# A change to a kernel

A Trainium2 kernel in Tile for eight cores. Each change is traced through the code before it is run; then its result is given, and at the end why.

## The inputs

From the reference program:

~~~python
D_MODEL = 1024
BATCH = 1
SEQ = 2048
DEPTH = 1
GRID_W = 64
CTX_LEN = 256
D_MIX = D_MODEL
D_CONF = D_MIX // 4
D_SC = D_MIX // 4
GLA_HEADS = 4
GLA_DK = D_MIX // 4 // GLA_HEADS
GLA_DV = D_MIX // 2 // GLA_HEADS
GLA_RANK = 16
GLA_TAU = 16.0
GLA_CHUNK = 32
CONF_K = 31
SC_K = 3
N_EXPERTS = 16
EC_FACTOR = 2
D_EXPERT = D_MODEL
EPS = 1e-6
CONF_IN = 2 * D_CONF
GLA_QK = GLA_HEADS * GLA_DK
GLA_V = GLA_HEADS * GLA_DV
SC_IN = 3 * D_SC
OFF_Q = CONF_IN
OFF_K = OFF_Q + GLA_QK
OFF_V = OFF_K + GLA_QK
OFF_AF = OFF_V + GLA_V
OFF_AB = OFF_AF + GLA_RANK
OFF_R = OFF_AB + GLA_RANK
OFF_SC = OFF_R + GLA_V
D_IN = OFF_SC + SC_IN
SPLITS = [OFF_Q, OFF_K, OFF_V, OFF_AF, OFF_AB, OFF_R, OFF_SC]
kernel_name = 'hybrid_conformer_gla_shortconv_ec_moe_dit'
~~~

The reference program's inputs, by name, type and shape, before any split over the cores:

~~~text
x: bfloat16 [1, 2048, 1024]
c: bfloat16 [1, 1024]
ctx: bfloat16 [1, 256, 1024]
c_ctx: bfloat16 [1024]
ada_w: bfloat16 [1, 1024, 6144]
ada_b: bfloat16 [1, 6144]
norm1_w: bfloat16 [1, 1024]
norm2_w: bfloat16 [1, 1024]
w_in: bfloat16 [1, 1024, 2848]
conf_dw_w: bfloat16 [1, 31, 256]
conf_dw_b: bfloat16 [1, 256]
conf_ln_w: bfloat16 [1, 256]
conf_ln_b: bfloat16 [1, 256]
gla_wa_f: bfloat16 [1, 16, 256]
gla_ba_f: bfloat16 [1, 256]
gla_wa_b: bfloat16 [1, 16, 256]
gla_ba_b: bfloat16 [1, 256]
gla_gn_w: bfloat16 [1, 512]
sc_w: bfloat16 [1, 3, 256]
sc_b: bfloat16 [1, 256]
w_out: bfloat16 [1, 1024, 1024]
router_w: bfloat16 [1, 1024, 16]
exp_w1: bfloat16 [1, 16, 1024, 1024]
exp_w3: bfloat16 [1, 16, 1024, 1024]
exp_w2: bfloat16 [1, 16, 1024, 1024]
final_norm_w: bfloat16 [1024]
~~~

## The kernel

This version passes the check below. Parts that the changes do not touch are left out, as marked.

~~~python
import numpy as np
import ml_dtypes
import concourse.bass as bass
from concourse import mybir
from concourse.libnrt import PhysicalAddress, get_dma_mask_from_physical, logical_to_physical_core_id
BF = mybir.dt.bfloat16
F16 = mybir.dt.float16
F32 = mybir.dt.float32
I32 = mybir.dt.int32
U32 = mybir.dt.uint32
A = mybir.AluOpType
AF = mybir.ActivationFunctionType
AX = mybir.AxisListType
P = 128
D = 1024
KT = 8
SEQ = 2048
TOK = 256
CAP = 256
WIN = 64
HW = WIN // 16
OVF = CAP - WIN
EPS = 1e-6
GROUPS = [list(range(8))]
O_Q, O_K, O_V, O_AF, O_R, O_SC, D_IN = 512, 768, 1024, 1536, 1568, 2080, 2848
def input_shard_spec():
    ax = ("core_a", "core_b", "hbm")
    return {
        "ada_w": (None, None, ax),
        "exp_w1": (None, ax, None, None),
        "exp_w3": (None, ax, None, None),
        "exp_w2": (None, ax, None, None),
    }
def _pid_table():
    rows = np.zeros((8, 170), np.float32)
    for r in range(8):
# ... lines 37 to 57 left out
    return rows
def _mask34():
    m = np.zeros((8, 96), np.float32)
    for r in range(8):
        f, b = float(r < 4), float(r >= 4)
        m[r, 0:16] = f
        m[r, 16:32] = b
        m[r, 32] = f
        m[r, 33] = b
        m[r, 64:96] = m[r, 0:32]
    return m
def kernel(tc, ins, outs):
    nc = tc.nc
    V, S, G, T, SY = nc.vector, nc.scalar, nc.gpsimd, nc.tensor, nc.sync
# ... lines 72 to 74 left out
    eye = np.eye(P, dtype=np.float32)
# ... lines 76 to 79 left out
    cb = np.concatenate([eye, wd, trl, blk, np.tile(np.arange(256)[None, :], (P, 1))], 1).astype(bf)
# ... lines 81 to 105 left out
    modr = nc.dram_tensor("modr", [24, P], F32)
    h2_all = nc.dram_tensor("h2_all", [SEQ, D], F16)
    ysend = [nc.dram_tensor("ysend%d" % e, [8 * WIN, D if e == 0 else D // 2], BF) for e in range(3)]
    ovf = [nc.dram_tensor("ovf%d" % e, [8 * OVF, D], BF) for e in range(2)]
    ovr = [nc.dram_tensor("ovr%d" % e, [8 * OVF, D], BF) for e in range(2)]
    def allgather(dst, src, pattern, local=False):
        with tc.collective(replica_groups=GROUPS, shared_outs=[dst], sems=1) as cc:
            (rv,) = cc.sems
            inc = cc.remote_dma_broadcast_einops(dst, src, remote_sem=rv, repeat=pattern)
            cc.wait_inc(rv, inc, acquire=[dst])
    def alltoall(dst, src, pattern):
        with tc.collective(replica_groups=GROUPS, shared_outs=[dst], sems=1) as cc:
            (rv,) = cc.sems
            inc = cc.remote_dma_broadcast_einops(dst, src, remote_sem=rv, rearrange=pattern)
            cc.wait_inc(rv, inc, acquire=[dst])
    with tc.sbuf_pool(name="const", bufs=1) as cp, tc.sbuf_pool(name="big", bufs=1) as wp, \
            tc.sbuf_pool(name="keep", bufs=1) as kp:
        cbt = cp.tile([P, 4 * P + 256], BF, name="cbt")
# ... lines 124 to 128 left out
        par = cp.tile([P, P], BF, name="par")
        par2 = cp.tile([P, P], BF, name="par2")
        pidt = cp.tile([P, 170], F32, name="pidt")
        ltm = cp.tile([P, 2 * P], I32, name="ltm")
        cft = cp.tile([P, 8], F32, name="cft")
        selt = cp.tile([6, P + 2], BF, name="selt")
        tvt = cp.tile([P, 16, 3], BF, name="tvt")
        d0t = cp.tile([P, 64], F32, name="d0t")
        ones2 = cp.tile([P, 256], BF, name="ones2")
        ones = ones2[:, 0:P]
        onef = cp.tile([P, P], F32, name="onef")
        eps = cp.tile([P, 1], F32, name="eps")
        one1 = cp.tile([P, 1], F32, name="one1")
        epso = cp.tile([P, 1], F32, name="epso")
        zrow = cp.tile([P, D], BF, name="zrow")
        dum = cp.tile([P, 1], F32, name="dum")
        M5b = kp.tile([P, D], F32, name="M5b")
        FNb = kp.tile([P, D], BF, name="FNb")
        rw = kp.tile([P, KT, 16], BF, name="rw")
        with tc.sbuf_pool(name="mix", bufs=1) as mp, tc.psum_pool(name="ps1", bufs=1) as pp:
            def ps():
                return pp.tile([P, 512], F32, name="mm", tag="mm", bufs=4)
            def pstr(dt=F16):
                return pp.tile([P, 1024], dt, name="tr", tag="tr", bufs=2)
            tc_ms = tc.manual_schedule(engines={mybir.EngineType.PE, mybir.EngineType.Activation, mybir.EngineType.DVE, mybir.EngineType.SP, mybir.EngineType.Pool})
            tc_ms.__enter__()
            adat = wp.tile([P, KT, 768], BF, name="adat", offset=49152)
            xt = mp.tile([P, 2, D], BF, name="xt", tag="t_sc")
            xh = mp.tile([2, D], BF, name="xh", tag="t_xh")
            cx = mp.tile([P, 2, D], BF, name="cx", tag="t_cx")
            xsrc = ins["x"][0]
            winA = wp.tile([P, KT, 1056], BF, name="winA", offset=0)
# ... lines 161 to 182 left out
            wap = mp.tile([96, 4, P], BF, name="wap")
            wac = mp.tile([96, 64], BF, name="wac")
            wac2 = mp.tile([96, 2, 64], BF, name="wac2")
            m34 = mp.tile([96, 1], F32, name="m34")
            aT = mp.tile([96, 512], F16, name="aT")
            Pp = mp.tile([P, 5, 257], F32, name="Pp")
# ... lines 189 to 203 left out
            parT = cp.tile([P, P], F32, name="parT")
            idf16 = cp.tile([P, P], F16, name="idf16")
            idf32 = cp.tile([P, P], F32, name="idf32")
            ss = mp.tile([P, 5], F32, name="ss")
# ... lines 208 to 211 left out
            sT = mp.tile([P, 16], F32, name="sT")
            S.activation(out=sT[:], in_=parT[:, 0:16], func=AF.Silu)
            S.preload_act_table_set("natural_log_exp_and_others")
            shl = mp.tile([P, 4, 8], BF, name="shl")
# ... lines 216 to 226 left out
            msb = mp.tile([P, 6, 2], F32, name="msb")
            mtmp = mp.tile([P, 6, 2], F32, name="mtmp")
# ... lines 229 to 231 left out
            mall = cp.tile([P, 8, 6, 2], F32, name="mall")
            allgather(mall[:], msb[:], "R p q c -> S p R q c")
            winC = wp.tile([P, KT, 512], BF, name="winC", offset=16896)
            winR = wp.tile([P, KT, 512], BF, name="winR", offset=25088)
            winS = wp.tile([P, KT, 768], BF, name="winS", offset=33280)
            wck = mp.tile([P, KT, 2, 64], BF, name="wck", tag="t_wck")
            wcv = mp.tile([P, KT, P], BF, name="wcv", tag="t_wcv")
# ... lines 239 to 262 left out
            xT = kp.tile([P, KT, 258], BF, name="xT", tag="xT")
            rs = mp.tile([P, 5], F32, name="rs")
            junk = wp.tile([P, D], BF, name="junk", offset=71680)
            junk2 = wp.tile([P, D], BF, name="junk2", offset=73728)
# ... lines 267 to 270 left out
            S.activation(out=rs[:, 0:3], in_=rs[:, 0:3], func=AF.Exp, scale=-0.5)
            def xtrans(k2):
                t = pstr(BF)
                for u in range(2):
                    k = 2 * k2 + u
                    for i in range(2):
                        T.transpose(t[:, u * 258 + i * P:u * 258 + (i + 1) * P], xt[:, i, k * P:(k + 1) * P], ident)
                    T.transpose(t[:, u * 258 + 256:u * 258 + 258], xh[0:2, k * P:(k + 1) * P], ident[0:2, 0:2])
                o_ = xT[:, 2 * k2:2 * k2 + 2, :].rearrange("p a n -> p (a n)")
                if k2 < 2:
                    S.activation(out=o_, in_=t[:, 0:516], func=AF.Copy)
                else:
                    V.tensor_copy(o_, t[:, 0:516])
# ... lines 284 to 291 left out
            dgr = wp.tile([P, 2, 3, P], BF, name="dgr", offset=65536 + 4096)
# ... lines 293 to 296 left out
            rsb = mp.tile([P, 1024], F32, name="rsb", tag="tB")
# ... lines 298 to 305 left out
            ssc = mp.tile([P, 2], F32, name="ssc")
            S.activation(out=junk[:], in_=cx[:, 0, :], func=AF.Square, accum_out=ssc[:, 0:1])
            xrt = mp.tile([P, KT * 258], F32, name="xr", tag="tX")
            xr = xrt[:].rearrange("p (k n) -> p k n", k=KT)
            def xrm(E, k2):
                E.tensor_tensor(out=xr[:, 2 * k2:2 * k2 + 2, :], in0=xT[:, 2 * k2:2 * k2 + 2, :], in1=rsb[:, 0:258].unsqueeze(1).to_broadcast([P, 2, 258]), op=A.mult)
            xrm(G, 1)
            xrm(V, 0)
            mod = cp.tile([P, 48, 2], F32, name="mod")
            V.tensor_tensor(out=mod[:], in0=mall[:].rearrange("p r q c -> p (r q) c"),
                            in1=parT[:, 32:80].unsqueeze(2).to_broadcast([P, 48, 2]), op=A.add)
            g1 = cp.tile([P, 8, 2], F32, name="g1")
            V.scalar_tensor_tensor(out=g1[:], in0=mod[:, 8:16, :], scalar=1.0,
                                   in1=parT[:, 16:24].unsqueeze(2).to_broadcast([P, 8, 2]), op0=A.add, op1=A.mult)
            xrm(G, 3)
            xrm(V, 2)
            cxn = wp.tile([P, 2, D], F16, name="cxn", offset=65536)
# ... lines 323 to 325 left out
            hT = mp.tile([P, 2, KT, 258], F16, name="hT")
            hcT = mp.tile([P, KT, 256], F16, name="hcT", tag="t_hc")
            hxt = mp.tile([P, 1024], F32, name="hxt", tag="tC")
            for k in range(KT):
                hx = hxt[:, (k % 3) * 260:(k % 3) * 260 + 258]
                S.activation(out=hx, in_=xr[:, k, :], func=AF.Identity, scale=g1[:, k, 0:1], bias=mod[:, k, 0:1])
                if k == 2:
# ... lines 333 to 335 left out
                V.tensor_copy(hT[:, 0, k, :], hx)
                V.tensor_tensor(out=hT[:, 1, k, :], in0=hx, in1=hT[:, 0, k, :], op=A.subtract)
            for i in range(2):
                G.tensor_scalar(out=cxn[:, i, :], in0=cx[:, i, :], scalar1=ssc[:, i:i + 1], scalar2=None, op0=A.mult)
            def proj(o_, w_, cols, n=256):
                for k in range(2 * KT):
                    T.matmul(o_, lhsT=w_[:, k // 2, cols], rhs=hT[:, k % 2, k // 2, 0:n], start=(k == 0), stop=(k == 2 * KT - 1))
            pa = ps()
            proj(pa[0:32, 0:256], winA, slice(O_AF - O_Q, O_AF - O_Q + 32))
            pq0 = ps()
            for i in range(2):
                proj(pq0[:, i * 256:(i + 1) * 256], winA, slice(256 * i, 256 * i + P))
            V.tensor_copy(aT[0:32, 0:256], pa[0:32, 0:256])
            V.tensor_tensor(out=aT[64:96, 0:256], in0=pa[0:32, 0:256], in1=aT[0:32, 0:256], op=A.subtract)
            lea = wp.tile([P, 5, 256], F32, name="lea", offset=57088)
            pz4 = pp.tile([P, 4, 256], F32, name="pz4", tag="oT", bufs=1)
            for dp in range(4):
                T.matmul(pz4[:, dp, :], lhsT=wap[:, dp, :], rhs=aT[:, 0:256], start=True, stop=True)
            qf = mp.tile([P, 2, 256], F32, name="qf")
            kf = mp.tile([P, 2, 256], F32, name="kf")
            qk16 = mp.tile([P, 2, 2, 256], F16, name="qk16")
            q16, k16 = qk16[:, 0, :, :], qk16[:, 1, :, :]
            def qkout(pr, pq_, pk_):
                S.activation(out=qf[:, pr, :], in_=pq_, func=AF.Copy, scale=0.125 / 64)
                S.activation(out=kf[:, pr, :], in_=pk_, func=AF.Copy)
                V.tensor_copy(qk16[:, 0, pr, :], qf[:, pr, :])
                V.tensor_copy(qk16[:, 1, pr, :], kf[:, pr, :])
# ... lines 363 to 367 left out
            for k4 in range(2):
# ... lines 369 to 372 left out
                ctt.append(t)
            def scan(dp, zsrc):
                V.scalar_tensor_tensor(out=lea[:, dp, :], in0=zsrc, scalar=0.0, in1=lea[:, dp, :], op0=A.min, op1=A.subtract)
                lr = lea[:, dp, ::-1] if dp in (2, 3) else lea[:, dp, :]
                V.tensor_tensor_scan(out=Pp[:, dp, 1:257], data0=ones2[:], data1=lr, initial=0.0, op0=A.mult, op1=A.add)
# ... lines 378 to 380 left out
            dT = mp.tile([P, 4, 256], F32, name="dT", tag="tA")
# ... lines 382 to 384 left out
            pq1 = ps()
            proj(pq1[:, 0:256], winA, slice(P, 2 * P))
            proj(pq1[:, 256:512], winA, slice(256 + P, 256 + 2 * P))
            vt = mp.tile([P, 2, 512], F16, name="vt")
            pvs = []
            def vproj(tt):
                pv = ps()
                for k in range(2 * KT):
                    T.matmul(pv[:], lhsT=hT[:, k % 2, k // 2, tt * P:(tt + 1) * P], rhs=winA[:, k // 2, O_V - O_Q:O_V - O_Q + 512], start=(k == 0), stop=(k == 2 * KT - 1))
                pvs.append(pv)
# ... lines 395 to 399 left out
            par2T = cp.tile([P, 80], F32, name="par2T")
# ... lines 401 to 403 left out
            cdg = [wp.tile([P, 31, P], BF, name="cdg%d" % ct, offset=(86016, 49152)[ct]) for ct in range(2)]
            cwt = mp.tile([P, 2, 31], F32, name="cwt")
            G.memset(zrow[:], 0.0)
            zp = mp.tile([P, 2, 4, 94], F16, name="zp")
# ... lines 408 to 412 left out
            gsb = mp.tile([P, 4], F32, name="gsb")
            V.tensor_copy(gsb[:], Pp[:, 0:4, 256])
            gall = mp.tile([P, 8, 4], F32, name="gall")
# ... lines 416 to 427 left out
            Pm = Pp[:, 0:4, 1:257]
            def dmul(out_f, k_f, e_f, out_b, k_b, e_b):
                V.tensor_tensor(out=out_f, in0=k_f, in1=e_f, op=A.mult)
                V.tensor_tensor(out=out_b, in0=k_b, in1=e_b, op=A.mult)
            kk = mp.tile([P, 4, 640], F16, name="kk")
            ek = wp.tile([P, 4, 640], F16, name="ek", offset=65536)
            eo = wp.tile([P, 4, 448], F16, name="eo", offset=65536 + 5120)
            S.activation(out=ek[:, :, 384:640], in_=dT[:], func=AF.Exp, scale=-1.0 / 16)
            ec1 = wp.tile([P, 256], F32, name="ec1", offset=62208)
# ... lines 437 to 439 left out
            ec2 = wp.tile([P, 256], F32, name="ec2", offset=63232)
# ... lines 441 to 450 left out
            dmul(kk[:, 0:2, 384:640], k16, ek[:, 0:2, 384:640], kk[:, 2:4, 384:640], k16, ek[:, 2:4, 384:640][:, :, ::-1])
            kcT = mp.tile([P, 256], F16, name="kcT")
            V.tensor_tensor(out=kcT[:], in0=pk[:, 0:256], in1=ec2[:], op=A.mult)
            vc = mp.tile([P, 2, P], F16, name="vc")
            V.tensor_copy(vc[:], pv[:, 0:256].rearrange("p (t v) -> p t v", t=2))
            kt_tok = wp.tile([P, 2, 5, P], F16, name="kt_tok", offset=45568)
# ... lines 457 to 462 left out
            usb = mp.tile([P, 5, P], F16, name="usb", tag="t_xh")
            uall = wp.tile([P, 8, 5, P], F16, name="uall", offset=75776)
# ... lines 465 to 478 left out
            def conf(ct):
                pc = ps()
                proj(pc[:, 256:512], winC, slice(256 + ct * P, 256 + (ct + 1) * P))
                proj(pc[:, 0:256], winC, slice(ct * P, (ct + 1) * P))
                return pc
            pcs = [conf(0), conf(1)]
            dkt = mp.tile([P, KT * 258], F32, name="dk", tag="tX")
# ... lines 486 to 491 left out
            dq = mp.tile([P, 4, 256], F32, name="dq", tag="tB")
            V.tensor_tensor(out=dq[:, :, 0:192].rearrange("p a (i n) -> p a i n", i=3), in0=Pm[:, :, 64:256].rearrange("p a (i n) -> p a i n", i=3),
                            in1=Pp[:, 0:4, 64:256:64].unsqueeze(3).to_broadcast([P, 4, 3, 64]), op=A.subtract)
            dd = mp.tile([P, 4, 256], F32, name="dd", tag="tC")
# ... lines 496 to 499 left out
            edq = wp.tile([P, 4, 256], F32, name="edq", offset=93952)
            edk = mp.tile([P, 4, 256], F32, name="edk", tag="tA")
# ... lines 502 to 504 left out
            cw = mp.tile([P, 4, 9, 8], F32, name="cw")
# ... lines 506 to 509 left out
            cl = mp.tile([P, 4, 9], F32, name="cl")
# ... lines 511 to 515 left out
            for ct in range(2):
                sg_ = wp.tile([P, 256], F32, name="sg_%d" % ct, offset=64256)
# ... lines 518 to 520 left out
            mixT = mp.tile([P, KT, 256], F16, name="mixT", tag="t_hc")
            def shortconv(ct):
                pg, px_, pb = ps(), ps(), ps()
                for (pt, base) in ((pg, 256), (px_, 512), (pb, 0)):
                    proj(pt[:, 0:258], winS, slice(base + ct * P, base + (ct + 1) * P), 258)
                cg = wp.tile([P, 258], F32, name="cg%d" % ct, offset=45568)
                S.activation(out=cg[:], in_=pg[:, 0:258], func=AF.Copy)
                zs = wp.tile([P, 258], F32, name="zs%d" % ct, offset=46656)
                V.tensor_tensor(out=zs[:, 1:258], in0=px_[:, 0:257], in1=cg[:, 0:257], op=A.mult)
                V.tensor_tensor(out=zs[:, 0:1], in0=px_[:, 257:258], in1=cg[:, 257:258], op=A.mult)
                V.tensor_scalar(out=zs[:, 0:1], in0=zs[:, 0:1], scalar1=pidt[:, 163:164], scalar2=None, op0=A.mult)
                V.tensor_scalar(out=zs[:, 257:258], in0=zs[:, 257:258], scalar1=pidt[:, 162:163], scalar2=None, op0=A.mult)
                acc = wp.tile([P, 256], F32, name="acc%d" % ct, offset=47744)
                V.tensor_scalar(out=acc[:], in0=zs[:, 0:256], scalar1=par2T[:, 68 + ct:69 + ct], scalar2=par2T[:, 74 + ct:75 + ct], op0=A.mult, op1=A.add)
                V.scalar_tensor_tensor(out=acc[:], in0=zs[:, 1:257], scalar=par2T[:, 70 + ct:71 + ct], in1=acc[:], op0=A.mult, op1=A.add)
                V.scalar_tensor_tensor(out=acc[:], in0=zs[:, 2:258], scalar=par2T[:, 72 + ct:73 + ct], in1=acc[:], op0=A.mult, op1=A.add)
                V.tensor_tensor(out=mixT[:, 6 + ct, :], in0=pb[:, 0:256], in1=acc[:], op=A.mult)
            shortconv(0)
            qo = wp.tile([P, 4, 2, 256], F16, name="qo", offset=8192)
            qd = wp.tile([P, 4, 2, 256], F32, name="qd", offset=0)
            kd = wp.tile([P, 4, 256], F32, name="kd", offset=12288)
            qst = mp.tile([P, 4, 256], F16, name="qst")
# ... lines 543 to 545 left out
            for I in range(1, 4):
                w_ = 64 * I
                dmul(kk[:, 0:2, o:o + w_], k16[:, :, 0:w_], ek[:, 0:2, o:o + w_],
                     kk[:, 2:4, o:o + w_], k16[:, :, 256 - w_:256], ek[:, 2:4, o:o + w_][:, :, ::-1])
                o += w_
            dmul(kd[:, 0:2, :], kf[:], edk[:, 0:2, :], kd[:, 2:4, :], kf[:], edk[:, 2:4, :][:, :, ::-1])
            for hb in range(2):
                hs = slice(hb * 64, hb * 64 + 64)
                dmul(qo[hs, 0:2, hb, 64:256], q16[hs, :, 64:256], eo[hs, 0:2, 0:192],
                     qo[hs, 2:4, hb, 0:192], q16[hs, :, 0:192], eo[hs, 2:4, 0:192][:, :, ::-1])
                dmul(qd[hs, 0:2, hb, :], qf[hs, :, :], edq[hs, 0:2, :], qd[hs, 2:4, hb, :], qf[hs, :, :], edq[hs, 2:4, :][:, :, ::-1])
            dmul(qst[:, 0:2, :], q16, eo[:, 0:2, 192:448], qst[:, 2:4, :], q16, eo[:, 2:4, 192:448][:, :, ::-1])
            dg = wp.tile([P, 36, P], F16, name="dg", offset=65536)
            G.tensor_tensor(out=dg[:], in0=ident.unsqueeze(1).to_broadcast([P, 36, P]),
                            in1=cl[:].rearrange("p a b -> p (a b)").unsqueeze(2).to_broadcast([P, 36, P]), op=A.mult)
            pcv = pp.tile([P, 512], F32, name="pcv", tag="tr", bufs=2)
# ... lines 562 to 565 left out
            zc = mp.tile([P, 2, 256], F32, name="zc", tag="t_wck")
            zcb = wp.tile([P, 2, 256], F16, name="zcb", offset=23872)
# ... lines 568 to 570 left out
            oT = pp.tile([P, 4, 256], F32, name="oT", tag="oT", bufs=1)
            sc = mp.tile([P, 2, 2, 2, 256], F16, name="sc", tag="t_sc")
            def scores(pr):
                so = [ps(), ps()]
                sd = pp.tile([P, 512], F32, name="sd", tag="tr", bufs=2)
# ... lines 576 to 613 left out
            wo = wp.tile([P, KT, D], BF, name="wo", offset=49152)
            SY.dma_start(out=wo[:], in_=ins["w_out"][0].rearrange("(k p) n -> p k n", p=P))
            ew = {}
            def expert_load(e, i, off, after=None):
                nm = ("exp_w1", "exp_w3", "exp_w2")[i]
                t = wp.tile([P, KT, D], BF, name="%s_%d" % (nm, e), offset=off)
                if after is not None:
                    G.tensor_copy(t[0:1, 0, 0:1], after)
                SY.dma_start(out=t[:], in_=ins[nm][0, e].rearrange("(k p) n -> p k n", p=P))
                ew[e, i] = t
# ... lines 624 to 633 left out
            g2 = cp.tile([P, 3, 8], F32, name="g2")
# ... lines 635 to 637 left out
            rwt = mp.tile([P, 1024], F32, name="rwt", tag="tA")
# ... lines 639 to 641 left out
            rwb = mp.tile([P, 2, 2, KT, 16], BF, name="rwb")
# ... lines 643 to 646 left out
            zsq = mp.tile([P, 2, 256], BF, name="zsq")
            S.activation(out=zsq[:], in_=zc[:], func=AF.Square)
            uctx = mp.tile([P, 4, P], F16, name="uctx", tag="t_uc")
# ... lines 650 to 658 left out
            sin = mp.tile([P, 2, 4, P], F16, name="sin")
# ... lines 660 to 663 left out
            rg = mp.tile([P, 4, 256], F16, name="rg", tag="t_wcv")
            def rproj(rr):
                pr_ = ps()
                for i in range(2):
                    proj(pr_[:, i * 256:(i + 1) * 256], winR, slice((2 * rr + i) * P, (2 * rr + i + 1) * P))
                return pr_
            prs = [rproj(0)]
            S.preload_act_table_set("natural_log_exp_and_others")
            osq = mp.tile([P, 4, 256], F16, name="osq", tag="t_xh")
# ... lines 673 to 682 left out
            rso5 = mp.tile([P, 5, 256], F32, name="rso5")
# ... lines 684 to 694 left out
            GB = wp.tile([P, 2, D], F32, name="GB", offset=86016)
            SY.dma_start(out=GB[:], in_=modr[0:16, :].rearrange("(a k) p -> a (k p)", a=2).unsqueeze(0).to_broadcast([P, 2, D]))
            SY.dma_start(out=M5b[:], in_=modr[16:24, :].rearrange("k p -> (k p)").unsqueeze(0).to_broadcast([P, D]))
            expert_load(0, 1, 16384)
# ... lines 699 to 718 left out
            S.preload_act_table_set("natural_log_exp_and_others")
            x1t = kp.tile([P, KT, 256], F32, name="x1T", tag="x1T")
            xsq = mp.tile([P, KT, 256], BF, name="xsq", tag="t_sc")
            xhl = mp.tile([P, KT * 258 * 2], BF, name="xhl", tag="tX")[:, 0:KT * 512].rearrange("p (a k n) -> p a k n", a=2, k=KT)
            plT = pp.tile([P, 512], F32, name="plT", tag="tr", bufs=2)
            pcr = pp.tile([P, 512], F32, name="pcr", tag="tr", bufs=2)
# ... lines 725 to 729 left out
            gb16 = wp.tile([P, 2, D], F16, name="gb16", offset=94208)
            V.tensor_copy(gb16[:], GB[:])
            def logits(dt2):
                for a, c in ((0, 0), (0, 1), (1, 0)):
                    for k in (2 * dt2, 2 * dt2 + 1):
                        for tt in range(2):
                            T.matmul(plT[:, tt * 16:(tt + 1) * 16], lhsT=xhl[:, a, k, tt * P:(tt + 1) * P], rhs=rwb[:, c, 0, k, :], start=(nmm[0] == 0), stop=True, skip_group_check=True)
                            nmm[0] += 1
                    if a == 0 and c == 1:
                        for k in (2 * dt2, 2 * dt2 + 1):
                            for tt in range(2):
                                T.matmul(plT[:, 64 + tt:65 + tt], lhsT=xsq[:, k, tt * P:(tt + 1) * P], rhs=ones[:, 0:1], start=False, stop=True, skip_group_check=True)
# ... lines 742 to 760 left out
            logits(2)
            logits(3)
            fes = mp.tile([P, 1024], F32, name="fes", tag="tB")
# ... lines 764 to 766 left out
            aff = kp.tile([P, 2, 16], F32, name="aff")
# ... lines 768 to 783 left out
            a3 = mp.tile([P, 2, 8, 3, 2], BF, name="a3", tag="t_xh")
# ... lines 785 to 790 left out
            a3T = mp.tile([48, 256], BF, name="a3T", tag="t_uc")
# ... lines 792 to 795 left out
            row6 = wp.tile([6, 8, 256], BF, name="row6", offset=49152)
            h2 = wp.tile([P, 2, D], F16, name="h2", offset=53248)
            alltoall(row6[:], a3T[:], "R (S c) t -> S c R t")
            hn = mp.tile([P, KT * 258 * 2], F16, name="hn", tag="tX")[:, 0:2 * D].rearrange("p (t d) -> p t d", t=2)
# ... lines 800 to 808 left out
        with tc.sbuf_pool(name="moe", bufs=1) as mp, tc.sbuf_pool(name="moew", bufs=2) as m2:
            slots = mp.tile([P, 4, 4], F32, name="slots")
            pT = mp.tile([P, 2, HW, 256], BF, name="pT")
            with tc.psum_pool(name="ps2", bufs=1) as pp:
                def ps():
                    return pp.tile([P, 512], F32, name="mm", tag="mm", bufs=2)
                def pstr(dt=F16):
                    return pp.tile([P, 1024], dt, name="tr", tag="tr", bufs=2)
                tc_m2 = tc.manual_schedule(engines={mybir.EngineType.PE, mybir.EngineType.Activation, mybir.EngineType.DVE})
                tc_m2.__enter__()
                big = [pp.tile([P, 1024], F32, name="big%d" % i, tag="big%d" % i, bufs=1) for i in range(2)]
                for q in range(4):
                    T.matmul(big[q // 2][:, (q % 2) * 512:(q % 2 + 1) * 512], lhsT=selt[:, 0:P], rhs=row6[:, 2 * q:2 * q + 2, :].rearrange("p r t -> p (r t)"), start=True, stop=True)
                x1 = mp.tile([P, 2, D], F32, name="x1")
                lo = mp.tile([P, 1], F32, name="lo")
                base = mp.tile([P, 1], F32, name="base")
                thr = mp.tile([P, 1], I32, name="thr")
                cnt = mp.tile([P, 1], F32, name="cnt")
                flg = mp.tile([P, 1], BF, name="flg")
                V.memset(lo[:], 0.0)
                cj = mp.tile([P, 1024], BF, name="cj", tag="t_ob")
                ca = mp.tile([P, 1024], BF, name="ca", tag="t_j2")
                sga = mp.tile([P, 1], F32, name="sga")
                V.tensor_scalar(out=thr[:], in0=cft[:, 1:2], scalar1=float(1 << 24), scalar2=None, op0=A.mult)
                for ps_i in range(4):
# ... lines 834 to 840 left out
                    if ps_i == 0:
                        pA = pp.tile([P, 512], F32, name="pA", tag="pA", bufs=1)
# ... lines 843 to 848 left out
                lo2 = mp.tile([P, 2], F32, name="lo2")
# ... lines 850 to 852 left out
                th = mp.tile([P, 2, 2], I32, name="th")
# ... lines 854 to 856 left out
                mk = mp.tile([P, 2, 2, 16], BF, name="mk")
                mge = mp.tile([P, 2, 16], BF, name="mge")
                Atj = mp.tile([P, 2, 16], F32, name="Atj")
# ... lines 860 to 867 left out
                inc = mp.tile([P, 4, 16], F32, name="inc")
                incf = inc[:].rearrange("p a j -> p (a j)")
                V.tensor_tensor_scan(out=incf, data0=d0t[:], data1=pc_[:, 64:128], initial=0.0, op0=A.mult, op1=A.add)
                for tt in range(2):
                    px = pp.tile([P, 1024], F32, name="px", tag="big%d" % tt, bufs=1)
# ... lines 873 to 875 left out
                need = mp.tile([P, 2], F32, name="need")
                V.tensor_scalar(out=need[:], in0=inc[:, 0:2, 15], scalar1=-1.0, scalar2=float(CAP), op0=A.mult, op1=A.add)
                V.tensor_scalar(out=need[:], in0=need[:], scalar1=0.0, scalar2=None, op0=A.max)
                off = mp.tile([P, 4, 16], F32, name="off")
                V.tensor_tensor(out=off[:].rearrange("p a j -> p (a j)"), in0=incf, in1=pc_[:, 64:128], op=A.subtract)
                pos = mp.tile([P, 4, 16], F32, name="pos")
                V.tensor_tensor(out=pos[:].rearrange("p a j -> p (a j)"), in0=off[:].rearrange("p a j -> p (a j)"), in1=pc_[:, 0:64], op=A.add)
                nb = need[:].unsqueeze(2).to_broadcast([P, 2, 16])
                sel_ = mp.tile([P, 2, 16], F32, name="sel_")
# ... lines 885 to 891 left out
                slm = mp.tile([P, 2, 16], F32, name="slm")
                V.scalar_tensor_tensor(out=slm[:], in0=pos[:, 0:2, :], scalar=1.0, in1=sel_[:], op0=A.add, op1=A.mult)
                V.tensor_scalar(out=slm[:], in0=slm[:], scalar1=-1.0, scalar2=None, op0=A.add)
                lp = mp.tile([P, 2, 16], F32, name="lp")
# ... lines 896 to 899 left out
                lps = mp.tile([P, 8, 2, 2], BF, name="lps")
                V.tensor_scalar(out=lps[:].rearrange("p s t e -> p e s t"), in0=lp[:].rearrange("p e (s t) -> p e s t", t=2), scalar1=-1.0, scalar2=None, op0=A.add)
                hi_ = mp.tile([P, 2, 16], F32, name="hi_")
                V.tensor_scalar(out=hi_[:], in0=slm[:], scalar1=float(P), scalar2=None, op0=A.is_ge)
                V.scalar_tensor_tensor(out=slm[:], in0=hi_[:], scalar=-float(P), in1=slm[:], op0=A.mult, op1=A.add)
                tv4 = mp.tile([P, 2, 16, 2, 4], BF, name="tv4")
                tvl = mp.tile([P, 2, 16, 4], BF, name="tvl")
# ... lines 907 to 912 left out
                idx = mp.tile([P, 4], U32, name="idx")
                dst = mp.tile([P, 4], U32, name="dst")
                dsf = mp.tile([P, 4, 2], F32, name="dsf")
                xss = []
                for e in range(2):
                    oh = mp.tile([P, 16, P], BF, name="oh%d" % e, tag="t_oh", bufs=2)
# ... lines 919 to 925 left out
                    for s_ in range(2 * e, 2 * e + 2):
                        xs = m2.tile([P, D], F16, name="xs", bufs=4)
# ... lines 928 to 930 left out
                V.tensor_scalar(out=dsf[:, :, 0], in0=slots[:, :, 2], scalar1=float(WIN), scalar2=-1.0, op0=A.mult, op1=A.add)
# ... lines 932 to 934 left out
                cn = mp.tile([1, 2, 8], F32, name="cn")
                cmx = mp.tile([1, 1], F32, name="cmx")
                call = mp.tile([1, 8], F32, name="call")
                cmi = mp.tile([1, 1], I32, name="cmi")
# ... lines 939 to 941 left out
                lpr = mp.tile([P, 8, 2, 2], BF, name="lpr")
# ... lines 943 to 947 left out
                xsT = mp.tile([P, KT, 512], F16, name="xsT")
            with tc.psum_pool(name="ps3", bufs=1) as pp:
# ... lines 950 to 952 left out
                def xst(e):
                    for u in range(2):
                        s_ = 2 * e + u
                        t = pp.tile([P, 1024], F16, name="tr", tag="tr", bufs=2)
                        for k in range(KT):
                            T.transpose(t[:, k * P:(k + 1) * P], xss[s_][:, k * P:(k + 1) * P], idf16[:])
                        tv_ = t[:].rearrange("p (k n) -> p k n", k=KT)
                        if u:
                            V.tensor_copy(xsT[:, :, s_ * P:(s_ + 1) * P], tv_)
                        else:
                            S.activation(out=xsT[:, :, s_ * P:(s_ + 1) * P], in_=tv_, func=AF.Copy)
                pqs, lfs = {}, {}
                def combine_pq(tt, e):
                    if e == 0:
                        pqs[tt] = m2.tile([P, 2, HW, 8, 16], BF, name="pq", bufs=1)
                        lfs[tt] = m2.tile([P, 8, 2], F32, name="lf")
                        V.tensor_copy(lfs[tt][:], lpr[:, :, tt, :])
                    pq, lf = pqs[tt], lfs[tt]
                    V.tensor_tensor(out=pq[:, e].rearrange("p h r l -> p r h l"), in0=iota[:, 0:WIN].rearrange("p (h l) -> p h l", h=HW).unsqueeze(1).to_broadcast([P, 8, HW, 16]),
                                    in1=lf[:, :, e].unsqueeze(2).unsqueeze(3).to_broadcast([P, 8, HW, 16]), op=A.is_equal)
                    V.tensor_tensor(out=pq[:, e], in0=pq[:, e], in1=aff[:, tt, e:16:2].unsqueeze(1).unsqueeze(3).to_broadcast([P, HW, 8, 16]), op=A.mult)
                def combine_pT(tt):
                    t = pp.tile([P, 1024], BF, name="tr", tag="tr", bufs=2)
                    for e in range(2):
                        for h in range(HW):
                            T.transpose(t[:, (HW * e + h) * P:(HW * e + h + 1) * P], pqs[tt][:, e, h, :, :].rearrange("p r l -> p (r l)"), ident)
                    V.tensor_copy(pT[:, :, :, tt * P:(tt + 1) * P], t[:, 0:2 * HW * P].rearrange("p (e h n) -> p e h n", e=2, h=HW))
                ew1, ew3, ew2 = [[ew.get((e, i)) for e in range(2)] for i in range(3)]
                yr = [mp.tile([P, HW, D], BF, name="yr0", tag="t_yr0")]
                yh = [mp.tile([P, HW, D // 2], BF, name="yh%d" % hf) for hf in range(2)]
                ysk = [[mp.tile([P, D], BF, name="ys0%d" % s_) for s_ in range(2)], [wp.tile([P, D], BF, name="ys1%d" % s_, offset=45056 + 2048 * s_) for s_ in range(2)]]
                sct = {}
                xst(0)
                for e in range(2):
                    hid = m2.tile([P, KT, 256], BF, name="hid")
                    for f in range(KT):
# ... lines 989 to 994 left out
                        ph = pp.tile([P, 512], F32, name="ph", tag="ph", bufs=3)
# ... lines 996 to 999 left out
                        sl = m2.tile([P, 256], BF, name="sl")
# ... lines 1001 to 1004 left out
                    def down(s_, hf, o_):
                        py = pp.tile([P, 512], F32, name="py", tag="py", bufs=2)
                        for f in range(KT):
                            T.matmul(py[:], lhsT=hid[:, f, s_ * P:(s_ + 1) * P], rhs=ew2[e][:, f, hf * 512:(hf + 1) * 512],
                                     start=(f == 0), stop=(f == KT - 1))
                        V.tensor_tensor(out=o_, in0=py[:], in1=M5b[:, hf * 512:(hf + 1) * 512], op=A.mult)
                    def scatter(q, s_, i_):
                        sct[q, s_] = G.indirect_dma_start(out=ysend[q][:, :], out_offset=bass.IndirectOffsetOnAxis(ap=dst[:, e * 2 + s_:e * 2 + s_ + 1], axis=0),
                                             in_=i_, in_offset=None, bounds_check=8 * WIN - 1, oob_is_err=False)
                        if s_:
                            tc.declare_no_dep(sct[q, 1].ins, sct[q, 0].ins, reason="the two scatters into a send buffer write different rows")
                    def send(q, o_):
                        alltoall(o_, ysend[q][:, :].rearrange("(s h l) d -> s h l d", s=8, h=HW), "R S h l d -> S (R l) h d")
                    if e == 0:
# ... lines 1019 to 1032 left out
                acc = [pp.tile([P, 512], F32, name="ph", tag="ph", bufs=3) for _ in range(3)] + [pp.tile([P, 512], F32, name="py", tag="py", bufs=2)]
                def combine(e, hf, tt):
                    for h in range(HW):
                        T.matmul(acc[2 * tt + hf][:], lhsT=pT[:, e, h, tt * P:(tt + 1) * P], rhs=yh[hf][:, h, :] if e else yr[0][:, h, hf * 512:(hf + 1) * 512],
                                 start=(e == 0 and h == 0), stop=(e == 1 and h == HW - 1), skip_group_check=True)
# ... lines 1038 to 1042 left out
                with tc.If(most > WIN):
                    of = mp.tile([P, 2, 32], F32, name="of")
                    od = mp.tile([P, 4], U32, name="od")
                    gi = mp.tile([P, 32], U32, name="gi")
# ... lines 1047 to 1060 left out
                    for e in range(2):
# ... lines 1062 to 1066 left out
                        for r in range(8):
                            for tt in range(2):
                                gr = wp.tile([P, D], BF, name="gr%d%d%d" % (e, r, tt), offset=40960 + 2048 * tt)
# ... lines 1070 to 1078 left out
                ob = mp.tile([P, 2, D], BF, name="ob", tag="t_ob")
                xf = wp.tile([P, 2, D], F32, name="xf", offset=32768)
                osb = [[wp.tile([P, 4, D], BF, name="osb%d%d" % (tt, g), offset=16384 * tt + 8192 * g) for g in range(2)] for tt in range(2)]
                ss = mp.tile([P, 2, 2], F32, name="ss3")
                rs = mp.tile([P, 2], F32, name="rs3")
                for tt in range(2):
                    junk = mp.tile([P, D], F32, name="junk2", tag="t_j2")
# ... lines 1086 to 1122 left out
~~~

## The check

Each version is built for the chip and then run in the instruction-level simulator with its race detector on. The run must end, and the outputs must be finite and agree with the reference within bounds. A version can fail by a data race, a semaphore race, a deadlock, NaN or inf, wrong values, a read of memory that it has not written, or a refusal by the build. The simulator fills memory that was never written with NaN and refuses most reads of bytes that still belong to an earlier tile. Tile gives a tile its slot at its first write; tiles of one tag take their slots in the order in which the code first writes them, while other ready work may be reordered; a deadlock over slots is found when the kernel is built. The race detector takes semaphore waits and drains, with what follows from them, as order. Queue order serves between TensorE's matmuls and transposes, except in the row-tile case below; on another engine it does not order a compute instruction's write after an earlier compute instruction's read, whatever the distance. It also counts as data races, when nothing orders them, two engines on one PSUM bank and 32-partition quadrant, reads included; two matmuls from different row tiles of one tiling mode into one bank and quadrant; and two Pool instructions in which different Q7 cores both read or both write the same 16 partitions, the cores being counted from each operand's start partition. A wait on an engine's compute instruction covers its earlier compute instructions. Most reads of SBUF or PSUM bytes last written under another tensor's name are refused, padding included.

## Change 1, to the kernel above

~~~diff
--- before.py
+++ after.py
@@ -23,6 +23,7 @@
 EPS = 1e-6
 GROUPS = [list(range(8))]
 O_Q, O_K, O_V, O_AF, O_R, O_SC, D_IN = 512, 768, 1024, 1536, 1568, 2080, 2848
+DBG = None
 def input_shard_spec():
     ax = ("core_a", "core_b", "hbm")
     return {
@@ -72,6 +73,12 @@
     out = outs[0]
     bf = ml_dtypes.bfloat16
     pid = nc.partition_id()
+    def dbg(name, ap):
+        if DBG is None:
+            return
+        d = nc.dram_tensor("dbg_" + name, list(ap.shape), ap.dtype)
+        SY.dma_start(out=d[tuple(slice(None) for _ in ap.shape)], in_=ap)
+        DBG[name] = "dbg_" + name
     eye = np.eye(P, dtype=np.float32)
     wd = np.ones((P, P), np.float32) + eye
     lt = (np.arange(P)[None, :] < np.arange(P)[:, None]).astype(np.int32)
@@ -314,6 +321,7 @@
             mod = cp.tile([P, 48, 2], F32, name="mod")
             V.tensor_tensor(out=mod[:], in0=mall[:].rearrange("p r q c -> p (r q) c"),
                             in1=parT[:, 32:80].unsqueeze(2).to_broadcast([P, 48, 2]), op=A.add)
+            dbg("mod", mod[:])
             g1 = cp.tile([P, 8, 2], F32, name="g1")
             V.scalar_tensor_tensor(out=g1[:], in0=mod[:, 8:16, :], scalar=1.0,
                                    in1=parT[:, 16:24].unsqueeze(2).to_broadcast([P, 8, 2]), op0=A.add, op1=A.mult)
@@ -328,23 +336,24 @@
             hxt = mp.tile([P, 1024], F32, name="hxt", tag="tC")
             for k in range(KT):
                 hx = hxt[:, (k % 3) * 260:(k % 3) * 260 + 258]
-                S.activation(out=hx, in_=xr[:, k, :], func=AF.Identity, scale=g1[:, k, 0:1], bias=mod[:, k, 0:1])
+                S.activation(out=hT[:, 0, k, :], in_=xr[:, k, :], func=AF.Identity, scale=g1[:, k, 0:1], bias=mod[:, k, 0:1])
                 if k == 2:
                     S.activation(out=junk[:], in_=cx[:, 1, :], func=AF.Square, accum_out=ssc[:, 1:2])
                     S.activation(out=ssc[:], in_=ssc[:], func=AF.Ln, scale=1.0 / D, bias=eps[:])
                     S.activation(out=ssc[:], in_=ssc[:], func=AF.Exp, scale=-0.5)
-                V.tensor_copy(hT[:, 0, k, :], hx)
-                V.tensor_tensor(out=hT[:, 1, k, :], in0=hx, in1=hT[:, 0, k, :], op=A.subtract)
+                V.scalar_tensor_tensor(out=hx, in0=xr[:, k, :], scalar=g1[:, k, 0:1], in1=hT[:, 0, k, :], op0=A.mult, op1=A.subtract)
+                V.tensor_scalar(out=hT[:, 1, k, :], in0=hx, scalar1=mod[:, k, 0:1], scalar2=None, op0=A.add)
             for i in range(2):
                 G.tensor_scalar(out=cxn[:, i, :], in0=cx[:, i, :], scalar1=ssc[:, i:i + 1], scalar2=None, op0=A.mult)
-            def proj(o_, w_, cols, n=256):
-                for k in range(2 * KT):
-                    T.matmul(o_, lhsT=w_[:, k // 2, cols], rhs=hT[:, k % 2, k // 2, 0:n], start=(k == 0), stop=(k == 2 * KT - 1))
+            def proj(o_, w_, cols, n=256, parts=1):
+                for k in range(KT):
+                    for c in range(parts):
+                        T.matmul(o_, lhsT=w_[:, k, cols], rhs=hT[:, c, k, 0:n], start=(k == 0 and c == 0), stop=(k == KT - 1 and c == parts - 1))
             pa = ps()
-            proj(pa[0:32, 0:256], winA, slice(O_AF - O_Q, O_AF - O_Q + 32))
+            proj(pa[0:32, 0:256], winA, slice(O_AF - O_Q, O_AF - O_Q + 32), parts=2)
             pq0 = ps()
             for i in range(2):
-                proj(pq0[:, i * 256:(i + 1) * 256], winA, slice(256 * i, 256 * i + P))
+                proj(pq0[:, i * 256:(i + 1) * 256], winA, slice(256 * i, 256 * i + P), parts=2)
             V.tensor_copy(aT[0:32, 0:256], pa[0:32, 0:256])
             V.tensor_tensor(out=aT[64:96, 0:256], in0=pa[0:32, 0:256], in1=aT[0:32, 0:256], op=A.subtract)
             lea = wp.tile([P, 5, 256], F32, name="lea", offset=57088)
@@ -382,9 +391,10 @@
             V.tensor_tensor(out=dT[:], in0=Pm, in1=Pp[:, 0:4, 256:257].to_broadcast([P, 4, 256]), op=A.subtract)
             for k in range(KT):
                 S.activation(out=hcT[:, k, :], in_=ctt[k // 4][:, (k % 4) * 256:(k % 4 + 1) * 256], func=AF.Identity, scale=g1[:, k, 1:2], bias=mod[:, k, 1:2])
+            dbg("hcT", hcT[:])
             pq1 = ps()
-            proj(pq1[:, 0:256], winA, slice(P, 2 * P))
-            proj(pq1[:, 256:512], winA, slice(256 + P, 256 + 2 * P))
+            proj(pq1[:, 0:256], winA, slice(P, 2 * P), parts=2)
+            proj(pq1[:, 256:512], winA, slice(256 + P, 256 + 2 * P), parts=2)
             vt = mp.tile([P, 2, 512], F16, name="vt")
             pvs = []
             def vproj(tt):
@@ -478,8 +488,8 @@
             allgather(uall[:], usb[:], "R p d v -> S p R d v")
             def conf(ct):
                 pc = ps()
-                proj(pc[:, 256:512], winC, slice(256 + ct * P, 256 + (ct + 1) * P))
-                proj(pc[:, 0:256], winC, slice(ct * P, (ct + 1) * P))
+                proj(pc[:, 256:512], winC, slice(256 + ct * P, 256 + (ct + 1) * P), parts=2)
+                proj(pc[:, 0:256], winC, slice(ct * P, (ct + 1) * P), parts=2)
                 return pc
             pcs = [conf(0), conf(1)]
             dkt = mp.tile([P, KT * 258], F32, name="dk", tag="tX")
@@ -522,7 +532,7 @@
             def shortconv(ct):
                 pg, px_, pb = ps(), ps(), ps()
                 for (pt, base) in ((pg, 256), (px_, 512), (pb, 0)):
-                    proj(pt[:, 0:258], winS, slice(base + ct * P, base + (ct + 1) * P), 258)
+                    proj(pt[:, 0:258], winS, slice(base + ct * P, base + (ct + 1) * P), 258, parts=2)
                 cg = wp.tile([P, 258], F32, name="cg%d" % ct, offset=45568)
                 S.activation(out=cg[:], in_=pg[:, 0:258], func=AF.Copy)
                 zs = wp.tile([P, 258], F32, name="zs%d" % ct, offset=46656)
@@ -661,11 +671,11 @@
             for hb in range(2):
                 hs = slice(hb * 64, hb * 64 + 64)
                 S.activation(out=sin[hs, hb, :, :].rearrange("p a n -> p (a n)"), in_=psi[hs, :], func=AF.Copy, scale=16.0)
-            rg = mp.tile([P, 4, 256], F16, name="rg", tag="t_wcv")
+            rg = wp.tile([P, 4, 256], F32, name="rg", offset=17408)
             def rproj(rr):
                 pr_ = ps()
                 for i in range(2):
-                    proj(pr_[:, i * 256:(i + 1) * 256], winR, slice((2 * rr + i) * P, (2 * rr + i + 1) * P))
+                    proj(pr_[:, i * 256:(i + 1) * 256], winR, slice((2 * rr + i) * P, (2 * rr + i + 1) * P), parts=2)
                 return pr_
             prs = [rproj(0)]
             S.preload_act_table_set("natural_log_exp_and_others")
@@ -695,7 +705,6 @@
             GB = wp.tile([P, 2, D], F32, name="GB", offset=86016)
             SY.dma_start(out=GB[:], in_=modr[0:16, :].rearrange("(a k) p -> a (k p)", a=2).unsqueeze(0).to_broadcast([P, 2, D]))
             SY.dma_start(out=M5b[:], in_=modr[16:24, :].rearrange("k p -> (k p)").unsqueeze(0).to_broadcast([P, D]))
-            expert_load(0, 1, 16384)
             pns = []
             for hp in range(2):
                 pn = ps()
@@ -716,6 +725,8 @@
                 hs2 = slice(2 * rr, 2 * rr + 2)
                 S.activation(out=rg[:, hs2, :].rearrange("p a n -> p (a n)"), in_=prs[rr][:], func=AF.Silu)
                 V.tensor_tensor(out=mixT[:, 2 + 2 * rr:4 + 2 * rr, :], in0=rg[:, hs2, :], in1=rso[:, hs2, :], op=A.mult)
+            dbg("mixT", mixT[:])
+            expert_load(0, 1, 16384)
             S.preload_act_table_set("natural_log_exp_and_others")
             x1t = kp.tile([P, KT, 256], F32, name="x1T", tag="x1T")
             xsq = mp.tile([P, KT, 256], BF, name="xsq", tag="t_sc")
@@ -758,6 +769,7 @@
                         S.activation(out=xhl[:, 0, d2, :], in_=x1t[:, d2, :], func=AF.Copy)
                         (V if dt2 == 3 else G).tensor_tensor(out=xhl[:, 1, d2, :], in0=x1t[:, d2, :], in1=xhl[:, 0, d2, :], op=A.subtract)
                         S.activation(out=xsq[:, d2, :], in_=x1t[:, d2, :], func=AF.Square)
+            dbg("x1T", x1t[:])
             logits(2)
             logits(3)
             fes = mp.tile([P, 1024], F32, name="fes", tag="tB")
@@ -781,6 +793,7 @@
                     for k in range(4):
                         for a in range(2):
                             T.matmul(p_[:, k * P:(k + 1) * P], lhsT=xhl[:, a, hf * 4 + k, tt * P:(tt + 1) * P], rhs=ident, start=(a == 0), stop=(a == 1))
+            dbg("aff", aff[:])
             a3 = mp.tile([P, 2, 8, 3, 2], BF, name="a3", tag="t_xh")
             afv = aff[:].rearrange("p t (s e) -> p t s e", e=2)
             V.tensor_copy(a3[:, :, :, 0, :], afv)
@@ -846,6 +859,7 @@
                     V.scalar_tensor_tensor(out=lo[:], in0=pn[:, 0:1], scalar=st, in1=lo[:], op0=A.mult, op1=A.add)
                     if ps_i < 3:
                         V.scalar_tensor_tensor(out=thr[:], in0=cft[:, 1:2], scalar=st / 64, in1=lo[:], op0=A.mult, op1=A.add)
+                dbg("lo", lo[:])
                 lo2 = mp.tile([P, 2], F32, name="lo2")
                 V.tensor_scalar(out=lo2[:], in0=cft[:, 2:4], scalar1=lo[:], scalar2=None, op0=A.mult)
                 pt_ = ps()
@@ -928,6 +942,7 @@
                         G.indirect_dma_start(out=xs[:], out_offset=None, in_=h2_all[:, :],
                                              in_offset=bass.IndirectOffsetOnAxis(ap=idx[:, s_:s_ + 1], axis=0))
                         xss.append(xs)
+                dbg("slots", slots[:])
                 V.tensor_scalar(out=dsf[:, :, 0], in0=slots[:, :, 2], scalar1=float(WIN), scalar2=-1.0, op0=A.mult, op1=A.add)
                 V.tensor_tensor(out=dsf[:, :, 0], in0=dsf[:, :, 0], in1=slots[:, :, 3], op=A.add)
                 V.tensor_scalar(out=dsf[:, :, 1], in0=slots[:, :, 3], scalar1=float(WIN), scalar2=65536.0, op0=A.is_gt, op1=A.mult)
~~~

### Trace

1. The hunks in order.
- Module level: `DBG = None`.
- `def dbg(name, ap)`: would make a DRAM tensor and an SP DMA. It is called on `mod`, `hcT`, `mixT`, `x1t`, `aff`, `lo` and `slots`.
- The `hT` loop: the ScalarE activation now writes `hT[:, 0, k, :]` (F16). Two VectorE operations write `hx` and `hT[:, 1, k, :]`.
- `proj` gains `parts=1` and a nested loop. The calls for `pa`, `pq0`, `pq1`, `conf`, `shortconv` and `rproj` pass `parts=2`.
- `rg`: from `mp` tag "t_wcv" F16 to `wp` offset 17408, F32.
- `expert_load(0, 1, 16384)`: from after the `M5b` load to after the loop that writes `mixT` from `rg`.

2. Does `dbg` emit anything? Its first statement is `if DBG is None: return`, and no printed line assigns `DBG` another value. No DRAM tensor and no DMA follow. The arguments are evaluated all the same, so each name must exist. `mod`, `hcT`, `mixT`, `x1t`, `aff`, `lo` and `slots` are all bound to tiles above their calls, and `[:]` on a tile only forms an access pattern. `SY` is bound before the definition. The seven calls add no instruction.

3. The `hT` loop, arithmetic. Before, `hx = xr*g1 + mod` in fp32, part 0 was its F16 rounding and part 1 the F16 residual. Now part 0 comes straight out of the activation `func=AF.Identity, scale=g1, bias=mod`. The Trainium skill says ScalarE computes in fp32 and fuses scale and bias, so part 0 is the same rounding.
Then `hx = (xr*g1) - hT0`, by `op0=A.mult, op1=A.subtract`, with the scalar applied to `in0` first. Last, `hT1 = hx + mod`. The sum is `xr*g1 + mod - hT0`, the residual with the right sign. The intermediate is close to `-mod`, so its fp32 rounding is about 2^-24 of that size, well below an F16 residual near 2^-12 of h. The value closes as equal for this purpose.

4. The `hT` loop, addresses. `hx` is `hxt[:, (k % 3)*260 : +258]`.
- k=0: columns 0..257. k=1: 260..517. k=2: 520..777. k=3: 0..257 again. k=7: 260..517.
- The highest column, 777, is under 1024. Each slice is written by the scalar_tensor_tensor directly before the tensor_scalar that reads it, so nothing unwritten is read.

`hxt` is now written and read on VectorE only. At k=3 the write over slice 0 follows the read of k=0 by the same engine; program order alone would not satisfy the detector, but these are accesses to a tracked tile, so Tile emits the wait. The same holds for the read of `hx` right after its write.

5. Cross-engine edges in that loop. `xr` rows 0,1,4,5 are written by VectorE (`xrm(V, 0)`, `xrm(V, 2)`) and rows 2,3,6,7 by GpSimd. VectorE now reads every row; at k=2 it needs the GpSimd write, again a tile dependency. It also reads `hT[:, 0, k, :]` from ScalarE, which the old subtract had to obtain from its own copy. All writers of `xr` stand above the loop, and in each trip the ScalarE write of `hT[:, 0, k, :]` stands before the VectorE read of it, so no cycle arises.
At k=2 ScalarE additionally runs the `junk` Square, Ln and Exp, which touch `cx`, `ssc` and `junk` only. `xr`'s tag tX passes later to `dk`, whose first write must wait for the new VectorE reads too, and those come earlier in the code.

6. Operand legality. `scalar_tensor_tensor` has in0 F32 SBUF, scalar `g1[:, k, 0:1]` F32 [P,1], in1 F16 SBUF, out F32. `tensor_scalar` takes one [P,1] F32 scalar and writes F16 to SBUF. All operands start at partition 0, so the two-quadrant hazard does not arise. No PSUM operand is involved.

7. `proj`. Old loop: k=0 uses weight 0, part 0; k=1 weight 0, part 1; k=15 weight 7, part 1. New with `parts=2`: (k=0,c=0), (0,1), ..., (7,1). The sequence is identical, `start` on the first and `stop` on (7,1). For `shortconv`, `258, parts=2` fills `n=258`.
Does any call fall to `parts=1`? With it only (0,0)..(7,0) run, start and stop still correct, and the low part is dropped. Every printed call passes 2; `vproj` keeps its own 16-trip loop. Left-out lines cannot be checked for another call; such a call would lose only an F16 residual against BF weights.

8. `rg` placement. Size: 4 × 256 × 4 = 4096 bytes per partition, so 17408..21504. Neighbours by printed offsets:
- `winA` 0..16896: disjoint.
- `winC` 16896..25088: overlaps.
- `qd` 0..8192, `qo` 8192..12288, `kd` 12288..16384: disjoint.
- `zcb` 23872..24896: disjoint.
- `winR` 25088..33280: disjoint.
- `ew[0,1]` 16384..32768: overlaps.

`winC` is read only by `conf(0)` and `conf(1)`, called at `pcs = [conf(0), conf(1)]`, far above. The first write of `rg` is the Silu activation; its slot needs `winC` released, and those matmuls precede it on every path.

9. `rg` against the expert weight. At the old position the load would have been written before the Silu, while `rg` held its range later. Is that overlap still there? The load now stands after the loop `for rr`, at the outer indentation, so both trips are past: rr=0 writes `rg[:, 0:2, :]` and reads it into `mixT[:, 2:4]`; rr=1 does `rg[:, 2:4, :]` and `mixT[:, 4:6]`. The DMA into `ew[0,1]` then waits for the last VectorE read of `rg`. First writes follow code order, `winC`, `zcb`, `rg`, `ew[0,1]`, so no slot cycle forms.

10. The later load on SP. SP is under manual schedule, so this DMA moves behind any SP DMA in between. Its wait is on VectorE work that stands earlier in the code, so an SP stall there cannot block its own predecessor. `winR` and `zcb`, which the load also covers, had to be finished for the old, earlier load; later is only safer. `ew[0,1]` is first used where `ew1, ew3, ew2` are gathered in the expert phase, well below, and `ew.get((0, 1))` finds it.

11. `rg` dtype and space. Silu reads PSUM fp32 and writes F32 to SBUF; `tensor_tensor` multiplies two SBUF tensors into F16 `mixT`. Both halves of `rg` are written before being read. The "t_wcv" slot loses a user; `wcv` alone still sets it at 8 × 128 × 2 = 2048 bytes, so `mp` does not grow. The end of `rg`, 21504, lies inside the range `wp` already covers.

12. Weighing. The riskiest new access is `rg` at 17408, over `winC` and under `ew[0,1]`. It closes by `pcs = [conf(0), conf(1)]` long before, and by `expert_load(0, 1, 16384)` now standing after the `rg` loop. The residual rewrite closes by its algebra, the matmul sequence is unchanged, and `dbg` is inert. What remains is an unseen tile at the new offset or an unseen `proj` call. The forecast is that the version should pass.

Verdict before the run: it passes the check (chance of passing: 90 in 100).

### Result

The version passed the check.

## Why change 1 passed

A near version deadlocked:

~~~text
concourse.bass_interp.DeadlockException: Deadlock detected!
Tile mm_1212 (needed by I-1230, InstMatmult from kernel.py::756) is waiting for a slot of tag 'mm' (without tag= or offset=, a tile's tag is its name) of pool 'ps1' (bufs=4); all of that tag's slots are held by mm_1095, mm_1154, mm_1210, mm_1211.
Tile rg_1094 (needed by I-1181, InstActivation from kernel.py::723) is waiting for a slot of tag 'offset=17408 bytes=4096 bufs=1 align_bytes=32' of pool 'big' (bufs=1); live tiles on the bytes of that tag's free slots: exp_w3_0_1146.
If the tiles on a line above must be live at the same time, raise bufs= for their tag or give some of them another tag.
[cut]
~~~

From that version to this one (the hunks that bear on the fault; 6 others are left out):

~~~diff
--- before.py
+++ after.py
@@ -702,5 +706,4 @@
             SY.dma_start(out=GB[:], in_=modr[0:16, :].rearrange("(a k) p -> a (k p)", a=2).unsqueeze(0).to_broadcast([P, 2, D]))
             SY.dma_start(out=M5b[:], in_=modr[16:24, :].rearrange("k p -> (k p)").unsqueeze(0).to_broadcast([P, D]))
-            expert_load(0, 1, 16384)
             pns = []
             for hp in range(2):
@@ -724,4 +727,5 @@
                 V.tensor_tensor(out=mixT[:, 2 + 2 * rr:4 + 2 * rr, :], in0=rg[:, hs2, :], in1=rso[:, hs2, :], op=A.mult)
             dbg("mixT", mixT[:])
+            expert_load(0, 1, 16384)
             S.preload_act_table_set("natural_log_exp_and_others")
             x1t = kp.tile([P, KT, 256], F32, name="x1T", tag="x1T")
~~~

The riskiest point is the placing of `rg` at offset 17408. It occupies 17408..21504 of pool 'big', inside the 16384..32768 of `expert_load(0, 1, 16384)`. Tile gives a slot at the first write, so whichever is written first takes the bytes.

In this version the load stands after the statements that write `rg` by Silu and read it into `mixT`. `rg` takes the bytes first, and the DMA waits for its last read. `winC`, the earlier owner, is last read by the matmuls of `pcs = [conf(0), conf(1)]`.

In the near version the load stood before `pns = []`, ahead of the Silu. Its message shows `rg_1094` waiting on bytes where `exp_w3_0_1146` is live. That weight is read only in the expert phase, which needs `mixT` and so `rg`: a cycle. The wait of `mm_1212` for tag 'mm' is likely a consequence, since `prs` tiles stay held until Silu reads them; the message names the four holders by number only, not by the lines that made them. The build found it, so nothing reached a chip.

In the kernel before the change the early load was harmless because `rg` lay in `mp` under tag "t_wcv". The rule comes from the checker's slot statement and the message. The six other differing hunks are not printed; they are marked above as not bearing on the fault.

The trace in hindsight. Step 9 decided it, with step 8's intervals: the load now follows both uses of `rg`, and it names the old position as the one in which the load would come first. Step 5 is wrong in one detail: at k=2 the Ln also reads `eps`, as its bias, so ScalarE touches more than `cx`, `ssc` and `junk`; nothing turns on it. Step 8's list leaves out `osb[1][0]`, printed at 16384..24576, which also covers the bytes of `rg`; its tile() call stands after the expert phase, so its first write comes after those of `rg` and `ew[0,1]`. Recounted: `rg` 4 × 256 × 4 = 4096 bytes, `winC` 16896..25088, the expert weight 16384 bytes, hx columns up to 777, all as written.

Step 10's statement about `winR` rested on the left-out second `rproj` call. Step 8 could not exclude a left-out tile at the new offset, and step 7 an unseen `proj` call with the default. The pass settles that neither breaks the check; it does not show that no such call or tile exists.

To carry over. When a tile moves to a fixed offset inside the range of a later-loaded weight, compare the order of their first writes and check that no use of the one written first needs the other.
